# A change to a kernel

A Trainium2 kernel in Tile. Each change is traced through the code before it is run; then its result is given, and at the end why.

## The inputs

From the reference program:

~~~python
D_MODEL = 1024
BATCH = 1
SEQ = 1024
DEPTH = 2
GRID_W = 64
CTX_LEN = 256
N_EVEN = (DEPTH + 1) // 2
N_ODD = DEPTH // 2
D_FF = 4 * D_MODEL
N_MOD = 6
EPS = 1e-6
F32 = jnp.float32
MLA_HEADS = 8
MLA_NOPE = 64
MLA_ROPE = 32
MLA_V = 64
MLA_QK = MLA_NOPE + MLA_ROPE
MLA_Q_RANK = 3 * D_MODEL // 8
MLA_KV_RANK = D_MODEL // 4
ROPE_THETA = 10000.0
Q_BLOCK = 128
GLA_HEADS = 4
GLA_DK = 64
GLA_DV = 128
GLA_GATE_RANK = 16
GLA_GATE_NORM = 16.0
GLA_CHUNK = 64
GDN_HEADS = 8
GDN_DK = 64
GDN_DV = 128
GDN_CONV = 3
GDN_CHUNK = 64
EVEN_SPLITS = (MLA_Q_RANK, MLA_KV_RANK, MLA_ROPE,
               GLA_HEADS * GLA_DK, GLA_HEADS * GLA_DK, GLA_HEADS * GLA_DV, GLA_HEADS * GLA_DV,
               2 * GLA_GATE_RANK)
EVEN_IN = 2240
MIX_WIDTH = MLA_HEADS * MLA_V + GLA_HEADS * GLA_DV
GDN_QKV = 2 * GDN_HEADS * GDN_DK + GDN_HEADS * GDN_DV
ODD_SPLITS = (GDN_QKV, GDN_HEADS * GDN_DV, 2 * GDN_HEADS, 2 * GDN_HEADS)
ODD_IN = 3104
GDN_WIDTH = GDN_HEADS * GDN_DV
def setup_inputs(seed: int = 0) -> dict:
    key = jax.random.key(seed)
    ks = iter(jax.random.split(key, 40))
    nrm = lambda shape, scale: jax.random.normal(next(ks), shape, F32) * scale
    gain = lambda shape: 1.0 + 0.05 * jax.random.normal(next(ks), shape, F32)
    d = D_MODEL
    dt = jnp.exp(jax.random.uniform(next(ks), (N_ODD, 2, GDN_HEADS), F32, np.log(1e-3), np.log(1e-1)))
    return {
        "x": nrm((BATCH, SEQ, d), 1.0),
        "c": nrm((BATCH, d), 1.0),
        "ctx": nrm((BATCH, CTX_LEN, d), 1.0),
        "c_ctx": nrm((d,), 1.0),
        "ada_w": nrm((DEPTH, d, N_MOD * d), 0.5 * d ** -0.5),
        "ada_b": nrm((DEPTH, N_MOD * d), 0.02),
        "norm1_w": gain((DEPTH, d)),
        "norm2_w": gain((DEPTH, d)),
        "mlp_w1": nrm((DEPTH, d, D_FF), d ** -0.5),
        "mlp_w2": nrm((DEPTH, D_FF, d), D_FF ** -0.5),
        "even_w_in": nrm((N_EVEN, d, EVEN_IN), d ** -0.5),
        "mla_q_norm": gain((N_EVEN, MLA_Q_RANK)),
        "mla_w_uq": nrm((N_EVEN, MLA_Q_RANK, MLA_HEADS * MLA_QK), MLA_Q_RANK ** -0.5),
        "mla_kv_norm": gain((N_EVEN, MLA_KV_RANK)),
        "mla_w_ukv": nrm((N_EVEN, MLA_KV_RANK, MLA_HEADS * (MLA_NOPE + MLA_V)), MLA_KV_RANK ** -0.5),
        "gla_gate_up": nrm((N_EVEN, 2, GLA_GATE_RANK, GLA_HEADS * GLA_DK), GLA_GATE_RANK ** -0.5),
        "gla_gate_bias": nrm((N_EVEN, 2, GLA_HEADS * GLA_DK), 0.1),
        "gla_o_norm": gain((N_EVEN, GLA_DV)),
        "even_w_out": nrm((N_EVEN, MIX_WIDTH, d), MIX_WIDTH ** -0.5),
        "gdn_w_in": nrm((N_ODD, d, ODD_IN), d ** -0.5),
        "gdn_conv_w": nrm((N_ODD, GDN_CONV, GDN_QKV), GDN_CONV ** -0.5),
        "gdn_a_log": jnp.log(jax.random.uniform(next(ks), (N_ODD, 2, GDN_HEADS), F32, 1.0, 16.0)),
        "gdn_dt_bias": dt + jnp.log(-jnp.expm1(-dt)),
        "gdn_o_norm": gain((N_ODD, GDN_DV)),
        "gdn_w_out": nrm((N_ODD, GDN_WIDTH, d), GDN_WIDTH ** -0.5),
        "final_norm": gain((d,)),
    }
def setup_inputs(seed=0):
    import zlib
    import numpy as np
    out = dict(_drawn_inputs(seed))
    spreads = {}
    factors = {'ctx': 2.806,
     'c_ctx': 2.895,
     'mla_q_norm': 8.0,
     'mla_w_uq': 3.226,
     'mla_kv_norm': 8.0,
     'gla_gate_bias': 8.0,
     'gla_o_norm': 7.385,
     'gdn_o_norm': 27.253,
     'norm2_w': 3.581}
    for name, (base, spread) in spreads.items():
        noise = np.random.default_rng([zlib.crc32(name.encode()), seed]).standard_normal(out[name].shape)
        drawn = base * np.exp(spread * noise) if base else spread * noise
        out[name] = jnp.asarray(drawn.astype(out[name].dtype))
    for name, factor in factors.items():
        out[name] = (out[name] * factor).astype(out[name].dtype)
    return out
~~~

## The kernel

This version passes the check below. Parts that the changes do not touch are left out, as marked.

~~~python
from contextlib import ExitStack
import numpy as np
import concourse.bass as bass
import concourse.tile as tile
from concourse import mybir
from concourse._compat import with_exitstack
F32 = mybir.dt.float32
F32R = mybir.dt.float32r
I32 = mybir.dt.int32
AF = mybir.ActivationFunctionType
ALU = mybir.AluOpType
AX = mybir.AxisListType
PSUM = bass.MemoryType.PSUM
DRAM = bass.MemoryType.DRAM
D = 1024
KD = D // 128
LAT = 1024
CTX = 256
T = LAT + CTX
NT = T // 128
NTL = LAT // 128
# ... lines 22 to 24 left out
BLOCKS = [(0, 512), (512, 512), (1024, 256)]
# ... lines 26 to 28 left out
def hybrid_backbone(ctx: ExitStack, tc: tile.TileContext, a, out, taps=None):
    nc = tc.nc
    taps = taps or {}
    V, S, G, PE = nc.vector, nc.scalar, nc.gpsimd, nc.tensor
    def pool(stack, name, bufs=1, **kw):
        return stack.enter_context(tc.tile_pool(name=name, bufs=bufs, reuse_waits="tile", **kw))
# ... lines 35 to 48 left out
    def pump(us):
        for it in list(lanes):
            gen, w = it
            t = us * w
            while t > 0:
# ... lines 54 to 58 left out
                if d is None:
# ... lines 60 to 64 left out
    def complete(gen):
        run(gen)
        lanes[:] = [it for it in lanes if it[0] is not gen]
    def run(gen):
        while True:
            try:
                next(gen)
            except StopIteration as e:
                return e.value
    def lane(gen, weight=1.0, front=False):
        lanes.insert(0 if front else len(lanes), (gen, weight))
        return gen
    cc = const.tile([128, KD, 2], F32, name="cc")
    nc.sync.dma_start(out=cc, in_=a["cc"])
    ident = const.tile([128, 128], F32, name="ident")
    nc.sync.dma_start(out=ident, in_=a["ident"])
    ones = const.tile([128, 1], F32, name="ones")
    V.memset(ones, 1.0)
    nw = const.tile([128, 5, KD], F32, name="nw")
# ... lines 84 to 86 left out
    sc = const.tile([128, KD, 2], F32, name="sc")
    S.activation(out=sc, in_=cc, func=AF.Silu)
    S.preload_act_table_set("natural_log_exp_and_others")
    mod = [modp.tile([128, 48, 2], F32, name=f"mod{l}") for l in range(2)]
    A1 = [modp.tile([128, KD, 2], F32, name=f"A1{l}") for l in range(2)]
    A2 = [modp.tile([128, KD, 2], F32, name=f"A2{l}") for l in range(2)]
    def ada_lane(l, mods, cols, wpool, accpool, ppool, ptag, wait=1):
        nj = cols // 128
        for m in mods:
            for u in range(m * D // cols, (m + 1) * D // cols):
                acc = [accpool.tile([128, cols], F32, name=f"acc{c}") for c in range(2)]
                for k in range(KD):
                    w = wpool.tile([128, cols], F32, name="adaw", tag="adaw")
                    nc.sync.dma_start(out=w, in_=a["adaw"][l, k * 128:(k + 1) * 128, u * cols:(u + 1) * cols])
                    for c in range(2):
                        if k == 0:
                            V.tensor_scalar(out=acc[c], in0=w, scalar1=sc[:, k, c:c + 1], scalar2=None, op0=ALU.mult)
                        else:
                            V.scalar_tensor_tensor(out=acc[c], in0=w, scalar=sc[:, k, c:c + 1], in1=acc[c], op0=ALU.mult, op1=ALU.add)
                        yield 0.1 + cols / 960
                for _ in range(wait):
                    yield None
                pt = ppool.tile([128, nj, 2], F32, name="adat", tag=ptag)
                for j in range(nj):
                    for c in range(2):
                        PE.matmul(pt[:, j, c:c + 1], acc[c][:, j * 128:(j + 1) * 128], ones, start=True, stop=True)
                us = slice(u * nj, (u + 1) * nj)
                V.tensor_tensor(out=mod[l][:, us, :], in0=pt, in1=adab[:, l, us].unsqueeze(2).to_broadcast([128, nj, 2]), op=ALU.add)
# ... lines 115 to 132 stand in the diff
            ada_scales(0, 0, slice(4 * half, 4 * half + 4))
    def ada_scales(l, which, ks=slice(0, KD)):
        dst, nrow, m = ((A1[l], l, 1), (A2[l], 2 + l, 4))[which]
        for c in range(2):
            V.scalar_tensor_tensor(out=dst[:, ks, c], in0=mod[l][:, m * 8 + ks.start:m * 8 + ks.stop, c], scalar=1.0, in1=nw[:, nrow, ks],
                                   op0=ALU.add, op1=ALU.mult)
    def split(src, hi, lo, lo_eng, hi_scale=None):
        if hi_scale is None:
            S.copy(out=hi, in_=src)
        else:
            S.activation(out=hi, in_=src, func=AF.Copy, scale=hi_scale)
        lo_eng.tensor_tensor(out=lo, in0=src, in1=hi.bitcast(F32), op=ALU.subtract)
    def load_w(src, wp, n=1024, wbufs=None, eng=None, sp=None):
        st = (sp or wp).tile([128, n], F32, name="wst", tag="wst", **({"bufs": wbufs} if wbufs else {}))
        nc.sync.dma_start(out=st, in_=src)
        hi = wp.tile([128, n], F32R, name="whi", tag="whi")
        lo = wp.tile([128, n], F32R, name="wlo", tag="wlo")
        split(st, hi, lo, eng or G)
        return hi, lo
    def mm3(ps, hi_w, lo_w, hi_x, lo_x, first, last):
        PE.matmul(ps, hi_w, hi_x, start=first, stop=False)
        PE.matmul(ps, hi_w, lo_x, start=False, stop=False)
        PE.matmul(ps, lo_w, hi_x, start=False, stop=last)
    def group(ps, n, nk, w, x, rate, every=1e9):
        t = 0.0
        for k in range(nk):
            mm3(ps[:, :n], *w(k), *x(k), k == 0, k == nk - 1)
# ... lines 160 to 163 left out
    def colk(w, k, m=None):
        return tuple(x[:, k * 128:(k + 1) * 128] for x in w)
# ... lines 166 to 169 left out
        V.tensor_scalar(out=m, in0=ssq, scalar1=-0.5 / (dim * g2), scalar2=-0.5 * EPS / g2, op0=ALU.mult, op1=ALU.add)
        V.tensor_scalar(out=s0, in0=m.bitcast(I32), scalar1=-0.5, scalar2=1597463007.0 - 2.0 ** 22 - 2.0 ** 30, op0=ALU.mult, op1=ALU.add)
        V.tensor_scalar(out=m2, in0=m, scalar1=3.375, scalar2=None, op0=ALU.mult)
        r = s0.bitcast(F32)
        V.tensor_tensor(out=t, in0=r, in1=r, op=ALU.mult)
        V.tensor_tensor(out=t, in0=t, in1=m, op=ALU.mult)
        V.scalar_tensor_tensor(out=t, in0=t, scalar=5.0 / 3.0, in1=t, op0=ALU.add, op1=ALU.mult)
        V.scalar_tensor_tensor(out=y, in0=t, scalar=1.25, in1=r, op0=ALU.add, op1=ALU.mult)
        V.tensor_tensor(out=t, in0=y, in1=y, op=ALU.mult)
        V.tensor_tensor(out=t, in0=t, in1=m2, op=ALU.mult)
        V.scalar_tensor_tensor(out=y, in0=t, scalar=2.25, in1=y, op0=ALU.add, op1=ALU.mult)
        return y
    def rsqrt_pool(p, ssq, n, dim):
        m, t, u, y = (p.tile([128, n], F32, name=x, tag=x) for x in ("rp_m", "rp_t", "rp_u", "rp_y"))
        s0 = p.tile([128, n], I32, name="rp_s", tag="rp_s")
        G.tensor_scalar(out=m, in0=ssq, scalar1=-0.5 / dim, scalar2=-0.5 * EPS, op0=ALU.mult, op1=ALU.add)
        G.tensor_scalar(out=s0, in0=m.bitcast(I32), scalar1=-0.5, scalar2=1597463007.0 - 2.0 ** 22 - 2.0 ** 30, op0=ALU.mult, op1=ALU.add)
        r = s0.bitcast(F32)
        for _ in range(3):
# ... lines 189 to 194 left out
    def stat_lane(hs, c0, n, tp, small, pp, ptag, dim, inc=False, engs=(V, G)):
        acc = []
        for i, h in enumerate(hs):
            sq = tp.tile([128, 512], F32, name="sq", tag="t")
            S.activation(out=sq[:, :n], in_=h[:, c0:c0 + n], func=AF.Square)
            if len(acc) < (1 if inc else 2) or (inc and i == len(hs) - 1):
                acc.append(sq)
            else:
                x = acc[0 if inc else i % 2]
                engs[i % 2].tensor_tensor(out=x[:, :n], in0=x[:, :n], in1=sq[:, :n], op=ALU.add)
            yield 0.4
        for _ in range(2 if inc else 1):
            yield None
        nt = n // 128
        st = pp.tile([128, 512], F32, name="st", tag=ptag)
        last = None
        for t in range(nt):
            for i, x in enumerate(acc):
                last = after(PE.matmul(st[:, t:t + 1], x[:, t * 128:(t + 1) * 128], ones, start=(i == 0), stop=(i == len(acc) - 1)), last)
        r = rsqrt_small(small, st[:, :nt], nt, dim)
        yield 1.2
        return r
    def spread(r, nt, pp, ptag):
        rb = pp.tile([128, 512], F32, name="rb", tag=ptag)
# ... lines 219 to 224 left out
    def norm_lane(hs, c0, n, A, B, dst, tp, small, pp, ptag, r=None, inc=False, rb=None, ks=range(KD)):
# ... lines 226 to 229 left out
        if rb is None:
            rb = spread(r, n // 128, pp, ptag)
# ... lines 232 to 245 left out
    class Act:
# ... lines 247 to 252 left out
        def at(self, k, c0, n):
            b = max(x for x in self.t if x <= c0)
            return tuple(self.t[b][i][k][:, c0 - b:c0 - b + n] for i in (1, 2))
# ... lines 256 to 268 left out
    small_t = keep.tile([128, T], F32, name="small_t")
    cq = [keep.tile([128, T], F32, name=f"cq{i}") for i in range(3)]
    ckv = [keep.tile([128, T], F32, name=f"ckv{i}") for i in range(2)]
# ... lines 272 to 276 left out
    ADAW = 1.3
    gla = {}
    def gla_gates(g):
        for h in range(4):
# ... lines 281 to 285 left out
                ps = g.pp.tile([128, 512], F32, name="ps", tag="p")
# ... lines 287 to 324 left out
            for t0 in (0, 4, 8):
                m = min(4, NT - t0)
                pt = g.pp.tile([128, 4, 128], F32, name="pt", tag="p")
# ... lines 328 to 411 left out
    def gla_tail(g, h, o, ssq):
        r = rsqrt_small(g.sm, ssq, NT, 128)
        V.tensor_tensor(out=o, in0=o, in1=r.unsqueeze(2).to_broadcast([128, NT, 128]), op=ALU.mult)
# ... lines 415 to 418 left out
        for (c0, n) in BLOCKS:
            gs = g.sb.tile([128, 512], F32, name="gs", tag="gtb", bufs=3)
            nc.sync.dma_start(out=gs[:, :n], in_=d_gs[h][:, c0:c0 + n])
            pt = g.pp.tile([128, 512], F32, name="pt", tag="p")
            for i in range(n // 128):
                PE.transpose(pt[:, i * 128:(i + 1) * 128], o[:, c0 // 128 + i, :], ident)
            V.scalar_tensor_tensor(out=gs[:, :n], in0=pt[:, :n], scalar=g.on, in1=gs[:, :n], op0=ALU.mult, op1=ALU.mult)
# ... lines 426 to 430 left out
    def gla_start():
# ... lines 432 to 435 left out
        g.pp = pool(gst, "gpp", 4, space=PSUM, side="right")
# ... lines 437 to 448 left out
        lane(gla_gates(g), 2.0)
        lane(gla_main(g), 2.0)
    with ExitStack() as e1:
        ap_ = pool(e1, "a0")
        a0 = Act()
        a0.add(ap_, "a0", BLOCKS)
        wp = pool(e1, "w0", 2)
        pp = pool(e1, "pp1", 4, space=PSUM)
        def dense0(chunks, blocks, rate=0.6, every=1e9, between=None, ws=None):
            ws = ws or [load_w(a["ewT"][m], wp) for m, _ in chunks]
            for b, (c0, n) in enumerate(blocks):
                for w, (_, dst) in zip(ws, chunks):
                    ps = pp.tile([128, 512], F32, name="ps", tag="p")
                    group(ps, n, KD, lambda k: colk(w, k), lambda k: a0.at(k, c0, n), rate, every)
                    dst(c0, n, ps)
                if between:
                    between(b)
        evp = pool(e1, "evd", 2)
        def to_dram(dst, func=None):
            def f(c0, n, ps):
                t = evp.tile([128, 512], F32, name="evt", tag="evt")
                if func is None:
# ... lines 471 to 475 left out
        def to_sb(dst):
            return lambda c0, n, ps: S.copy(out=dst[:, c0:c0 + n], in_=ps[:, :n])
        with ExitStack() as e2:
            xp = pool(e2, "x0")
            tmp = pool(e2, "tmp0", 5)
            small = pool(e2, "sm0", 2)
            xs = [xp.tile([128, T], F32, name=f"x{k}") for k in range(KD)]
            def load_x(b):
                c0, n = BLOCKS[b]
                for k in range(KD):
                    nc.sync.dma_start(out=xs[k][:, c0:c0 + n], in_=a["xT"][k * 128:(k + 1) * 128, c0:c0 + n])
            def norm0(b, **kw):
                c0, n = BLOCKS[b]
                return norm_lane(xs, c0, n, A1[0], mod[0][:, 0:8, :], lambda k: a0.at(k, c0, n), tmp, small, pp, "p", **kw)
            c0, n = BLOCKS[0]
# ... lines 491 to 523 stand in the diff
            dense0(first, BLOCKS[2:], 0.8, 1.6, None, ws0)
        with ExitStack() as e2:
            aw = pool(e2, "aw1", 5, side="right")
            ac = pool(e2, "ac1", 2, side="right")
            ada = lane(ada_lane(0, (2, 3, 4), 512, aw, ac, pp, "p", 2), ADAW)
            wn = pool(e2, "wn0", 1)
            def dense_N(dst):
                his, los = [], []
                for q in range(4):
                    st = wp.tile([128, 1024], F32, name="wst", tag="wst")
# ... lines 534 to 536 left out
                    split(st, hi.rearrange("p a b -> p (a b)"), lo.rearrange("p a b -> p (a b)"), G)
                    his.append(hi)
                    los.append(lo)
                for t in range(NT):
                    ps = pp.tile([128, 512], F32, name="ps", tag="p")
                    for k in range(KD):
                        hx, lx = a0.at(k, t * 128, 128)
# ... lines 544 to 546 left out
                        PE.matmul(ps, lx, hw, start=False, stop=(k == KD - 1))
                    dst(t, ps)
                    pump(4.5)
            dense0([(2, to_dram(d_gq[1]))], BLOCKS, 0.9)
            dense0([(4, to_dram(d_gk[1]))], BLOCKS, 0.9)
            def gv_out(t, ps):
                v = evp.tile([128, 512], F32, name="evt", tag="evt")
                S.copy(out=v, in_=ps)
                nc.sync.dma_start(out=d_gv[t * 128:(t + 1) * 128, :], in_=v)
            dense_N(gv_out)
            complete(ada)
# ... lines 558 to 561 left out
            st = pp.tile([128, 512], F32, name="ps", tag="p")
# ... lines 563 to 570 left out
        def latent_lane(j, hs, w0, dim):
# ... lines 572 to 575 left out
            for (c0, n) in BLOCKS:
                rb = pp.tile([128, 512], F32, name="ps", tag="p")
                for t in range(n // 128):
                    PE.matmul(rb[:, t * 128:(t + 1) * 128], r[:, c0 // 128 + t:c0 // 128 + t + 1].to_broadcast([128, 128]), ident,
                              start=True, stop=True)
                for i, x in enumerate(hs):
                    xb = x[:, c0:c0 + n]
                    V.scalar_tensor_tensor(out=xb, in0=xb, scalar=mn_w[:, w0 + i:w0 + i + 1], in1=rb[:, :n], op0=ALU.mult, op1=ALU.mult)
                    yield 0.6
        def latent(j, i, hs):
            def f(c0, n, ps):
                S.copy(out=hs[i][:, c0:c0 + n], in_=ps[:, :n])
                sq = evp.tile([128, 512], F32, name="evt", tag="evt")
                S.activation(out=sq[:, :n], in_=ps[:, :n], func=AF.Square)
                lane(lat_stat(j, i, c0, n, sq), front=True)
            dense0([((5, 8)[j] + i, f)], BLOCKS, 0.8, 1.6)
            if i == len(hs) - 1:
                pump(0.1)
                pump(0.1)
                lane(latent_lane(j, hs, (0, 3)[j], (384, 256)[j]))
        for i in range(4):
            dense0([(10 + i, to_dram(d_gs[i], AF.Silu))], BLOCKS, 0.8, 1.6)
            gla["gs", i] = True
            for j, c, hs in (((1, 0, ckv),), ((1, 1, ckv),), ((0, 0, cq), (0, 1, cq), (0, 2, cq)), ())[i]:
                latent(j, c, hs)
    if "gq" in taps:
        for nm, dd in (("gq", d_gq), ("gk", d_gk)):
# ... lines 603 to 614 stand in the diff
            ps = pp.tile([128, 512], F32, name="S", tag=tag)
            for k in range(kt):
                mm3(ps[:, :n], hi[:, k * 128:(k + 1) * 128], lo[:, k * 128:(k + 1) * 128],
                    xh[k][:, c0:c0 + n], xl[k][:, c0:c0 + n], k == 0, k == kt - 1)
            yield c0, n, ps[:, :n]
    with ExitStack() as e2:
        rp = pool(e2, "rope")
        cosT = rp.tile([128, LAT], F32, name="cosT")
        sinT = rp.tile([128, LAT], F32, name="sinT")
        nc.scalar.dma_start(out=cosT, in_=a["cosT"])
# ... lines 625 to 635 stand in the diff
            if c0 < LAT:
                V.tensor_tensor(out=kp, in0=small_t[0:32, cs], in1=cosT[0:32, cs], op=ALU.mult)
                V.tensor_tensor(out=k2, in0=small_t[32:64, cs], in1=sinT[32:64, cs], op=ALU.mult)
                G.tensor_tensor(out=kp, in0=kp, in1=k2, op=ALU.add)
            else:
                G.tensor_copy(out=kp, in_=small_t[0:32, cs])
            kph, kpl = (tmp.tile([32, 512], F32R, name=x, bufs=1)[:, :n] for x in ("kph", "kpl"))
            split(kp, kph, kpl, G)
            G.dma_start(out=d_kp[0][:, cs], in_=kph)
            G.dma_start(out=d_kp[1][:, cs], in_=kpl)
        for t in range(NT):
            ps = pp.tile([128, 512], F32, name="pv", tag="p")
            x0 = slice(t * 128, (t + 1) * 128)
            for k in range(2):
                wvh, wvl = wv[k]
                PE.matmul(ps, ckh[k][:, x0], wvh, start=(k == 0), stop=False)
# ... lines 652 to 658 stand in the diff
            wpe = [load_w(a["uq"][4 + g + 2 * i], wp, 384, eng=V) for i in range(2)]
            for (c0, n, p1), (_, _, p2) in zip(*(proj(0, "uq", 3, cqh, cql, w, pp, "p") for w in wpe)):
                pef = tmp.tile([128, 512], F32, name="pef")
                pes = tmp.tile([128, 512], F32, name="pes")
                peh = tmp.tile([128, 512], F32R, name="peh")
                pel = tmp.tile([128, 512], F32R, name="pel")
                if c0 < LAT:
                    V.tensor_tensor(out=pef[:, :n], in0=p1, in1=cosT[:, c0:c0 + n], op=ALU.mult)
                    V.tensor_tensor(out=pes[:, :n], in0=p2, in1=sinT[:, c0:c0 + n], op=ALU.mult)
                    V.tensor_tensor(out=pef[:, :n], in0=pef[:, :n], in1=pes[:, :n], op=ALU.add)
                else:
                    S.copy(out=pef[:, :n], in_=p1)
                S.activation(out=peh[:, :n], in_=pef[:, :n], func=AF.Copy, scale=MLA_SCALE)
# ... lines 672 to 680 left out
    at = pool(ea, "at", side="right")
    Kh = [at.tile([97, T], F32R, name=f"Kh{i}") for i in range(3)]
    Kl = [at.tile([97, T], F32R, name=f"Kl{i}") for i in range(3)]
    Qh = [[at.tile([97, n], F32R, name=f"Qh{i}_{c0}") for c0, n in BLOCKS] for i in range(3)]
    Ql = [[at.tile([97, n], F32R, name=f"Ql{i}_{c0}") for c0, n in BLOCKS] for i in range(3)]
    Vh = [at.tile([128, NT, 128], F32R, name=f"Vh{i}") for i in range(3)]
    Vl = [at.tile([128, NT, 64], F32R, name=f"Vl{i}") for i in range(3)]
# ... lines 688 to 697 stand in the diff
    act1 = Act()
    act1_stack, elp = ExitStack(), ExitStack()
    mix = Act()
    lp, wm = [None, 2], [None]
    def stage_pools():
        apool = pool(act1_stack, "actA")
        mix.add(apool, "mx", BLOCKS[:1])
        wm[0] = pool(act1_stack, "wm", 3)
        lp[0] = pool(elp, "lo0", 3)
    def prep0(k, b, eng):
        c0, n = BLOCKS[b]
# ... lines 709 to 715 left out
        split(x[:, :n], *mix.at(k, c0, n), eng)
    with ExitStack() as e2:
        vp = pool(e2, "vp", 1, side="right")
        Pp = pool(e2, "Pp", 6, side="right")
        op_ = pool(e2, "op", 2, side="right")
        small = pool(e2, "sma", 4, side="right")
        ppS = pool(e2, "ppS", 5, space=PSUM)
        ppA = pool(e2, "ppA", 2, space=PSUM)
        ppR = pool(e2, "ppR", 1, space=PSUM)
        def pair_ops(m):
            sl = [(2 * m + i) % 3 for i in range(2)]
            wk, wq = load_w(a["ukvk"][m], wp, 256, eng=G if m else V), load_w(a["uq"][m], wp, 384, eng=G if m else V)
# ... lines 728 to 730 left out
            for c0, n, ps in proj(m, "ukvk", 2, ckh, ckl, wk, ppS, "S"):
                for i in range(2):
                    split(ps[64 * i:64 * i + 64, :], Kh[sl[i]][0:64, c0:c0 + n], Kl[sl[i]][0:64, c0:c0 + n], V)
                yield
            for b, (c0, n, ps) in enumerate(proj(m, "uq", 3, cqh, cql, wq, ppS, "S")):
                for i in range(2):
                    g, r0 = (2 * m + i) // 4, 32 * ((2 * m + i) % 4)
                    qh, ql = Qh[sl[i]][b], Ql[sl[i]][b]
                    S.activation(out=qh[0:64, :], in_=ps[64 * i:64 * i + 64, :], func=AF.Copy, scale=MLA_SCALE)
# ... lines 740 to 744 left out
            for i in range(2):
                x = vf[:, :, i * 64:(i + 1) * 64]
                split(x, Vh[sl[i]][:, :, 0:64], Vl[sl[i]], G)
            yield
        def max_ops(hd, b):
            c0, n = BLOCKS[b]
            kb = BLOCKS if b < 2 else BLOCKS[2:]
            qh, kh = Qh[hd % 3][b], Kh[hd % 3]
            mx = small.tile([128, 4, 3], F32, name="mx")
            mr = small.tile([128, 4], F32R, name="mr")
            for qt in range(n // 128):
                for j, (k0, kn_) in enumerate(kb):
                    ps = ppS.tile([128, 512], F32, name="M", tag="S")
                    PE.matmul(ps[:, :kn_], qh[0:96, qt * 128:(qt + 1) * 128], kh[0:96, k0:k0 + kn_], start=True, stop=True)
                    V.tensor_reduce(out=mx[:, qt, j:j + 1], in_=ps[:, :kn_], axis=AX.X, op=ALU.max)
                    yield
            V.tensor_reduce(out=mr[:, :n // 128], in_=mx[:, :n // 128, :len(kb)], axis=AX.X, op=ALU.max)
            yield
            pr = ppR.tile([128, 512], F32, name="pr")
            for qt in range(n // 128):
                PE.matmul(pr[:, qt * 128:(qt + 1) * 128], mr[:, qt:qt + 1].to_broadcast([128, 128]), identr, start=True, stop=True)
# ... lines 766 to 785 left out
        def rcp_ops(m, c0, n):
# ... lines 787 to 790 left out
            for _ in range(3):
                yield
            sq = small.tile([128, 8], F32, name="sq")
# ... lines 794 to 799 left out
        for hd in range(8):
            for b in range(3):
                ks = range(NT) if b < 2 else range(NTL, NT)
                steps += [(hd, b, j, j == NT - 1) for j in ks]
# ... lines 804 to 807 left out
        for _ in jobs:
            next(pj, None)
        jobs = []
        for hd, b, j, last in steps:
# ... lines 812 to 815 left out
            c0, n = BLOCKS[b]
            ps = ppS.tile([128, 512], F32, name="S", tag="S")
            ko = slice(j * 128, (j + 1) * 128)
            mm3(ps[:, :n], Kh[hd % 3][:, ko], Kl[hd % 3][:, ko], Qh[hd % 3][b], Ql[hd % 3][b], True, True)
# ... lines 820 to 823 left out
            if j % 2:
                S.copy(out=ph[:, :n], in_=P_[:, :n])
# ... lines 826 to 830 left out
            if (hd, b, j) == (6, 0, 0):
                el.close()
                stage_pools()
                stage = [4, 5, 6, 7, 0, 1, 2]
            if hd == 6 and b < 2 and j % 2 and stage:
                prep0(stage.pop(0), 0, G)
            if (hd, b, j) == (7, 1, 4):
                wo0 = [load_w(a["ewo"][0], wm[0], wbufs=2)]
# ... lines 839 to 843 left out
            for _ in range(2):
                if jobs and next(jobs[0], 1):
                    jobs.pop(0)
            pend.append((hd, b, j, last, ph, pl))
            if len(pend) > 4:
                pv(pend.pop(0))
        for st in pend:
            pv(st)
        for x in rcps:
            run(x)
    ea.close()
    elp.close()
    hp_stack = ExitStack()
    hp = pool(hp_stack, "hres", side="right")
# ... lines 858 to 869 stand in the diff
            stats = []
            todo = list(prep[i + 1]) if i + 1 < len(passes) else []
            cs = slice(blks[0][0], blks[-1][0] + blks[-1][1])
            for m in range(KD):
                for p0, t0, n in span:
# ... lines 875 to 881 stand in the diff
                    c = 0 if c0 < LAT else 1
                    V.scalar_tensor_tensor(out=h[m][:, c0:c0 + n], in0=ps[:, :n], scalar=mod[l][:, 16 + m, c:c + 1],
                                           in1=h[m][:, c0:c0 + n], op0=ALU.mult, op1=ALU.add)
                    if m == 0:
                        stats.append(stat_only(c0, h, c0, n, tp, rk, pn, "n", D))
                    st = stats[blks.index((c0, n))]
                    next(st)
                    if m == KD - 1:
                        lane(st)
                if m:
                    per = -(-len(todo) // (KD - m))
                    for f in todo[:per]:
                        f()
                    todo = todo[per:]
            for x in stats:
                complete(x)
            if i == 0:
                (c0, n), = blks
# ... lines 900 to 906 stand in the diff
            tp = pool(e1, "tmpr", 4 if then else 12)
            hpool = pool(e1, "hid", 4)
            small = pool(e1, "smm", 1)
            pp = pool(e1, "ppm", 3, space=PSUM)
            rate = 0.35
            def hidden(fs, between=None):
                ws = [load_w(a["w1"][l, f], wp, wbufs=2) for f in fs]
                ths = [(hpool.tile([128, ntok], F32R, name="th", tag="hh"), hpool.tile([128, ntok], F32R, name="tl", tag="hl")) for f in fs]
                for b, (c0, n) in enumerate(blocks):
                    for w, (th, tl) in zip(ws, ths):
                        ps = pp.tile([128, 512], F32, name="ps1", tag="p1")
                        group(ps, n, KD, lambda k: colk(w, k), lambda k: act.at(k, c0, n), 0.8 if between else rate, 1.6)
# ... lines 919 to 921 left out
                        split(r[:, :n], th[:, c0:c0 + n], tl[:, c0:c0 + n], V)
                    if between:
                        between(b)
                hid.extend(ths)
            hid = []
            nls = lanes_in(tp, small, pp, "p1")
            cur = [lane(nls.pop(0))] if nls else []
            def between(b):
                if cur:
                    complete(cur.pop())
# ... lines 932 to 937 stand in the diff
                if not last:
                    for f in range(done + len(hid), done + ng + groups[g + 1]):
                        hidden([f])
                w2 = [load_w(a["w2"][l, done + i], wp, wbufs=2) for i in range(ng)]
                if last and then:
                    then()
                its = [(m, b) for b in tail_blocks for m in range(KD)] if last else [(m, b) for m in range(KD) for b in blocks]
                for m, (c0, n) in its:
                    ps = pp.tile([128, 512], F32, name="ps2", tag="p2", bufs=4)
                    for i in range(ng):
                        th, tl = hid[i]
                        hi, lo = w2[i]
                        mm3(ps[:, :n], hi[:, m * 128:(m + 1) * 128], lo[:, m * 128:(m + 1) * 128],
# ... lines 951 to 954 left out
                    if last:
                        if m == 0:
                            tl_ = tail(tp, small, pp, "p1", c0, n)
                        if tl_:
                            next(tl_)
                            if m == KD - 1:
                                lane(tl_)
                    pump(ng * n / 800 * (0.6 if last else rate))
                del hid[:ng]
                done += ng
            drain()
    apool = pool(act1_stack, "actB")
    mix.add(apool, "mx", BLOCKS[2:])
    act1.add(apool, "m0", BLOCKS[:1])
    with ExitStack() as e1:
# ... lines 970 to 983 stand in the diff
        for k in range(KD):
            nc.sync.dma_start(out=taps["h1"][k], in_=h[k])
    with ExitStack() as e1:
# ... lines 987 to 1000 stand in the diff
    d_h = dram.tile([KD, 128, T], F32, name="d_h")
    d_X = [dram.tile([128, NC, 3, 64], F32, name=f"d_X{m}") for m in range(4)]
    d_v1 = [dram.tile([128, NC, 128], F32, name=f"d_v1{m}") for m in range(4)]
    d_YA = [dram.tile([2, 128, NC, 2, 64], F32, name=f"d_YA{m}") for m in range(4)]
    d_g1 = dram.tile([KD, 128, LAT], F32, name="d_g1")
    for k in range(KD):
        nc.sync.dma_start(out=d_h[k, :, :LAT], in_=h[k][:, :LAT])
    LATE = 3
    sx = ExitStack()
    e0 = ExitStack()
    with ExitStack() as e1:
        pp = pool(e1, "pp1d", 4, space=PSUM)
        def dense1(chunks, blocks, rate=0.75, every=1e9, between=None):
            ws = [w1s.pop() if w1s else load_w(a["owT"][m], wm[0], wbufs=2) for m, _ in chunks]
            for b, (c0, n) in enumerate(blocks):
                for w, (_, dst) in zip(ws, chunks):
                    ps = pp.tile([128, 512], F32, name="ps", tag="p")
                    group(ps, n, KD, lambda k: colk(w, k), lambda k: act1.at(k, c0, n), rate, every)
# ... lines 1019 to 1021 left out
        with ExitStack() as e2:
            kc = pool(e2, "kc")
            small = pool(e2, "smk", 2)
            cv = pool(e2, "cv", 2)
            ptp = pool(e2, "ptp", 4, space=PSUM)
# ... lines 1027 to 1029 left out
            nc.sync.dma_start(out=i2, in_=a["e2"])
# ... lines 1031 to 1037 left out
            def conv_out(m):
                y = cv.tile([128, T], F32, name="y")
                edge = small.tile([128, 1], F32, name="edge")
                def put(c0, n, ps):
                    S.activation(out=y[:, c0:c0 + n], in_=ps[:, :n], func=AF.Copy, scale=cw[:, m, 1:2])
                    if c0 == 0:
                        S.copy(out=edge, in_=ps[:, n - 1:n])
# ... lines 1045 to 1058 left out
            def qk_lane(y, nt, gain, m, key):
                yield None
                nat = cv.tile([128, NT, 128], F32, name="nat", tag="nat")
                ssq = small.tile([128, NT, 2], F32, name="ssq")
                for t0 in range(0, nt, 4):
                    n = min(4, nt - t0)
                    pt = ptp.tile([128, 4, 128], F32, name="pt", tag="t")
                    for i in range(n):
                        PE.transpose(pt[:, i, :], y[:, tok(t0 + i)], ident)
# ... lines 1068 to 1081 left out
                xT = cv.tile([128, T], F32, name="xT", bufs=1)
                for t0 in range(0, nt, 4):
                    n = min(4, nt - t0)
                    pt = ptp.tile([128, 4, 128], F32, name="pt", tag="t")
# ... lines 1086 to 1090 left out
            def v_lane(y, hh):
                yield None
                vn = cv.tile([128, NT, 128], F32, name="vn", tag="nat")
                for t0 in range(0, NT, 4):
                    n = min(4, NT - t0)
                    pt = ptp.tile([128, 4, 128], F32, name="pt", tag="t")
# ... lines 1097 to 1105 left out
            with ExitStack() as e3:
                tmp = pool(e3, "tmp1", 6)
                nl = [lane(norm_of(1, A1, 0, act1, *BLOCKS[1], (tmp, small, ptp, "t"), r=rstat[512]))]
# ... lines 1109 to 1211 left out
            def inv_lane():
                for m in sets:
# ... lines 1214 to 1233 left out
                    X = iv.tile([128, 32, 32], F32, name="X")
# ... lines 1235 to 1265 left out
            def inv_tail(m, Nv, U, Y):
# ... lines 1267 to 1269 left out
                for z in range(2):
                    pq = ptp.tile([128, 16, 32], F32, name="pq", tag="t")
# ... lines 1272 to 1335 left out
        def load_x(n=99):
            while xorder and xfree and n:
                n -= 1
                m, w = xorder.pop(0)
                b = xfree.pop(0)
                cs = slice(4 * w, 4 * w + 4)
                for hp_ in range(2):
                    rr = slice(64 * hp_, 64 * hp_ + 64)
                    for k in ((slice(0, 3),) if w < 4 else (0, 1)):
                        nc.sync.dma_start(out=b[0][rr, :, k, rr], in_=d_X[m][rr, cs, k, :])
                nc.sync.dma_start(out=b[1], in_=d_v1[m][:, cs, :])
                xwin[m, w] = b
# ... lines 1348 to 1372 left out
    mix = Act()
# ... lines 1374 to 1379 left out
    small = pool(op_stack, "sms", 2)
# ... lines 1381 to 1391 left out
    def prep1(m, g, gl, ptp):
# ... lines 1393 to 1397 left out
        pt = ptp.tile([128, 4, 128], F32, name="pt", tag="pt")
# ... lines 1399 to 1412 left out
    with ExitStack() as e1:
# ... lines 1414 to 1419 left out
        xfree.extend(xwindow(1, j, (G, G)) for j in range(2))
# ... lines 1421 to 1423 left out
        def scan_round(items, prev):
# ... lines 1425 to 1432 left out
            pq = [t[:, 0, :] for t in pb]
# ... lines 1434 to 1470 left out
                        V.scalar_tensor_tensor(out=S2, in0=it["S"], scalar=ge[it["s1"]], in1=pS[it["i"]], op0=ALU.mult, op1=ALU.add)
# ... lines 1472 to 1498 left out
        for m0 in (0, 2):
            sts = [[None, None], [None, None]]
# ... lines 1501 to 1551 left out
    def final_lane(tp, small, pp, ptag, c0, n):
        r = yield from stat_lane(h, c0, n, tp, small, pp, ptag, D, True, (G, G))
        rb = spread(r, n // 128, pp, ptag)
# ... lines 1555 to 1571 left out
def prep(inputs):
# ... lines 1573 to 1588 left out
    cq, ckv, kpe, gq, gk, gv, gg, gl = (w[:, o[i]:o[i + 1]] for i in range(8))
    sw = np.arange(32).reshape(2, 2, 8)[:, ::-1, :].reshape(-1)
    small = np.concatenate([kpe, kpe[:, sw], gl, np.zeros((D, 32), f)], 1)
# ... lines 1592 to 1645 left out
~~~

## The check

Each version is built for the chip and then run in the instruction-level simulator with its race detector on. The run must end, and the outputs must be finite and agree with the reference within bounds. A version can fail by a data race, a semaphore race, a deadlock, NaN or inf, wrong values, a read of memory that it has not written, or a refusal by the build. The simulator fills memory that was never written with NaN and refuses most reads of bytes that still belong to an earlier tile. Tile gives a tile its slot at its first write; tiles of one tag take their slots in the order in which the code first writes them, while other ready work may be reordered; a deadlock over slots is found when the kernel is built. The race detector takes semaphore waits and drains, with what follows from them, as order. Queue order serves between TensorE's matmuls and transposes, except in the row-tile case below; on another engine it does not order a compute instruction's write after an earlier compute instruction's read, whatever the distance. It also counts as data races, when nothing orders them, two engines on one PSUM bank and 32-partition quadrant, reads included; two matmuls from different row tiles of one tiling mode into one bank and quadrant; and two Pool instructions in which different Q7 cores both read or both write the same 16 partitions, the cores being counted from each operand's start partition. A wait on an engine's compute instruction covers its earlier compute instructions. Most reads of SBUF or PSUM bytes last written under another tensor's name are refused, padding included.

## Change 1, to the kernel above

~~~diff
--- before.py
+++ after.py
@@ -115,18 +115,27 @@
             for which, src in ((0, 1), (1, 4)):
                 if m == src:
                     ada_scales(l, which)
-    def ada_first(m, half, wpool, ypool, ppool):
+    def ada_load(m, half, ws):
+        u = 2 * m + half
+        for k in range(KD):
+            c = u * 512
+            for w in ws[k]:
+                nc.sync.dma_start(out=w, in_=a["adaw"][0, k * 128:(k + 1) * 128, c:c + w.shape[1]])
+                c += w.shape[1]
+    def ada_first(m, half, ws, sel, ypool, ppool):
         u = 2 * m + half
         py = ppool.tile([128, 512], F32, name="py", tag="q")
         for k in range(KD):
-            w = wpool.tile([128, 512], F32, name="adaw", tag="adaw")
-            nc.sync.dma_start(out=w, in_=a["adaw"][0, k * 128:(k + 1) * 128, u * 512:(u + 1) * 512])
-            PE.matmul(py[:2], sc[:, k, :], w, start=(k == 0), stop=(k == KD - 1))
+            z = 32 * (k % 4)
+            c = 0
+            for w in ws[k]:
+                PE.matmul(py[z:z + 32, c:c + w.shape[1]], sel[1][:, k, :], w, start=(k < 4), stop=(k >= 4 and w is ws[k][-1]), tile_position=(0, z))
+                c += w.shape[1]
         y = ypool.tile([128, 512], F32, name="evt", tag="evt")
-        V.tensor_copy(out=y[:2], in_=py[:2])
+        V.tensor_copy(out=y, in_=py)
         pt = ppool.tile([128, 4, 2], F32, name="adat", tag="q")
         for j in range(4):
-            PE.matmul(pt[:, j, :], y[:2, j * 128:(j + 1) * 128], ident[:2, :2], start=True, stop=True)
+            PE.matmul(pt[:, j, :], y[:, j * 128:(j + 1) * 128], sel[0], start=True, stop=True)
         us = slice(u * 4, u * 4 + 4)
         V.tensor_tensor(out=mod[0][:, us, :], in0=pt, in1=adab[:, 0, us].unsqueeze(2).to_broadcast([128, 4, 2]), op=ALU.add)
         if m == 1:
@@ -491,33 +500,45 @@
             first = [(0, to_sb(small_t)), (1, to_dram(d_gq[0])), (3, to_dram(d_gk[0]))]
             pq = pool(e2, "ppq", 3, space=PSUM)
             e3 = ExitStack()
-            aw = pool(e3, "aw0", 6)
-            ada_first(1, 0, aw, evp, pq)
+            wx = pool(e2, "wx", 1)
+            sx = pool(e3, "sx")
+            sel = (sx.tile([128, 2], F32, name="sel"), sx.tile([128, KD, 32], F32, name="scz"))
+            V.tensor_reduce(out=sel[0], in_=ident.rearrange("p (g c) -> p c g", c=32)[:, 0:2, :], axis=AX.X, op=ALU.add)
+            V.memset(sel[1], 0.0)
+            V.tensor_copy(out=sel[1][:, :, 0:2], in_=sc)
+            late = [[x[:, j * 512:(j + 1) * 512]] for x in cq + ckv + [small_t] for j in range(2)]
+            late += [[xs[k][:, 1024:], xs[k + 1][:, 1024:]] for k in range(0, KD, 2)]
+            late = [late[:8], late[8:]]
             load_x(0)
-            ada_first(0, 0, aw, evp, pq)
+            ada_load(1, 0, late[0])
+            ada_first(1, 0, late[0], sel, evp, pq)
+            ws0 = [load_w(a["ewT"][m], wp) for m in (0, 1)]
+            ada_load(0, 0, late[1])
+            ws0.append(load_w(a["ewT"][3], wx))
             r0 = run(stat_lane(xs, c0, n, tmp, small, pq, "q", D))
             rb = spread(r0, n // 128, pp, "p")
-            ws0 = [load_w(a["ewT"][m], p) for m, p in ((0, wp), (1, wp))]
-            pss = [pp.tile([128, 512], F32, name="ps", tag="p") for _ in range(2)]
+            ada_first(0, 0, late[1], sel, evp, pq)
+            ada_load(1, 1, late[0])
+            ada_load(0, 1, late[1])
+            load_x(1)
+            load_x(2)
+            pss = [pp.tile([128, 512], F32, name="ps", tag="p") for _ in range(3)]
             for half in range(2):
+                ks = range(4 * half, 4 * half + 4)
                 if half:
-                    ada_first(1, 1, aw, evp, pq)
-                    load_x(1)
-                    ada_first(0, 1, aw, evp, pq)
-                    load_x(2)
-                    r1 = run(stat_lane(xs, 512, 512, tmp, small, pq, "q", D))
-                run(norm0(0, rb=rb, ks=range(4 * half, 4 * half + 4)))
-                for k in range(4 * half, 4 * half + 4):
-                    for w, ps in zip(ws0, pss):
-                        mm3(ps[:, :n], *colk(w, k), *a0.at(k, c0, n), k == 0, k == KD - 1)
+                    ada_first(1, 1, late[0], sel, evp, pq)
+                    ada_first(0, 1, late[1], sel, evp, pq)
+                run(norm0(0, rb=rb, ks=ks))
+                for ms in ((0, 1), (2,)):
+                    for k in ks:
+                        for m in ms:
+                            mm3(pss[m][:, :n], *colk(ws0[m], k), *a0.at(k, c0, n), k == 0, k == KD - 1)
+                    if half and 0 in ms:
+                        r1 = run(stat_lane(xs, 512, 512, tmp, small, pq, "q", D))
             e3.close()
-            wx = pool(e2, "wx", 1)
-            ws0.append(load_w(a["ewT"][3], wx))
             for (_, dst), ps in zip(first, pss):
                 dst(c0, n, ps)
-            nl = lane(norm0(1, r=r1))
-            dense0(first[2:], BLOCKS[:1], 0.8, 1.6, None, ws0[2:])
-            complete(nl)
+            complete(lane(norm0(1, r=r1)))
             lane(norm0(2))
             dense0(first, BLOCKS[1:2], 0.8, 1.6, None, ws0)
             drain()
@@ -603,12 +624,12 @@
             for i in range(2):
                 nc.sync.dma_start(out=taps[nm][i], in_=dd[i])
     el = ExitStack()
+    wp = pool(el, "wa", 3)
     hip = pool(el, "hip")
+    ckh = [hip.tile([128, T], F32R, name=f"ckh{i}") for i in range(2)]
+    ckl = [hip.tile([128, T], F32R, name=f"ckl{i}") for i in range(2)]
     cqh = [hip.tile([128, T], F32R, name=f"cqh{i}") for i in range(3)]
-    ckh = [hip.tile([128, T], F32R, name=f"ckh{i}") for i in range(2)]
     cql = [hip.tile([128, T], F32R, name=f"cql{i}") for i in range(3)]
-    ckl = [hip.tile([128, T], F32R, name=f"ckl{i}") for i in range(2)]
-    wp = pool(el, "wa", 2)
     def proj(m, nm, kt, xh, xl, w, pp, tag):
         hi, lo = w
         for (c0, n) in BLOCKS:
@@ -625,11 +646,19 @@
         nc.scalar.dma_start(out=sinT, in_=a["sinT"])
         tmp = pool(e2, "tmpq", 2)
         pp = pool(e2, "ppq", 4, space=PSUM)
-        wv = [load_w(a["ukvv"][:, k * 512:(k + 1) * 512], wp, 512) for k in range(2)]
-        for hs, hh, hl in ((ckv, ckh, ckl), (cq, cqh, cql)):
-            for (c0, n) in BLOCKS:
-                for i, x in enumerate(hs):
-                    split(x[:, c0:c0 + n], hh[i][:, c0:c0 + n], hl[i][:, c0:c0 + n], (V, G)[i % 2])
+        sts = []
+        for k in range(2):
+            sts.append(wp.tile([128, 512], F32, name="wst", tag="wst"))
+            nc.sync.dma_start(out=sts[k], in_=a["ukvv"][:, k * 512:(k + 1) * 512])
+        wv = []
+        for (c0, n) in BLOCKS:
+            for i, x in enumerate(ckv):
+                split(x[:, c0:c0 + n], ckh[i][:, c0:c0 + n], ckl[i][:, c0:c0 + n], V if c0 else (V, G)[i % 2])
+            if not c0:
+                for k in range(2):
+                    wv.append(tuple(wp.tile([128, 512], F32R, name=x, tag=x) for x in ("whi", "wlo")))
+                    split(sts[k], *wv[k], (V, G)[k])
+        later = [(cq[i][:, c0:c0 + n], cqh[i][:, c0:c0 + n], cql[i][:, c0:c0 + n], (V, G)[i % 2]) for c0, n in BLOCKS for i in range(3)]
         for (c0, n) in BLOCKS:
             cs = slice(c0, c0 + n)
             kp, k2 = (tmp.tile([32, 512], F32, name=x, bufs=1)[:, :n] for x in ("kp", "k2"))
@@ -652,7 +681,12 @@
                 PE.matmul(ps, ckh[k][:, x0], wvl, start=False, stop=False)
                 PE.matmul(ps, ckl[k][:, x0], wvh, start=False, stop=(k == 1))
             vo = tmp.tile([128, 512], F32, name="vo")
-            S.copy(out=vo, in_=ps)
+            if t % 2:
+                S.copy(out=vo, in_=ps)
+            else:
+                V.tensor_copy(out=vo, in_=ps)
+            if later:
+                split(*later.pop(0))
             nc.sync.dma_start(out=d_v[t * 128:(t + 1) * 128, :], in_=vo)
             pump(1.3)
         for g in range(2):
@@ -688,10 +722,10 @@
     identr = at.tile([128, 128], F32R, name="identr")
     S.copy(out=identr, in_=ident)
     for i in range(3):
-        S.copy(out=Kh[i][96:97, :], in_=ident[96:97, 96:97].to_broadcast([1, T]))
+        G.tensor_copy(out=Kh[i][96:97, :], in_=ident[96:97, 96:97].to_broadcast([1, T]))
         S.activation(out=Kl[i][96:97, :], in_=ident[96:97, 96:97].to_broadcast([1, T]), func=AF.Copy, scale=0.0)
         for q in Ql[i]:
-            S.activation(out=q[96:97, :], in_=ident[96:97, 96:97].to_broadcast([1, q.shape[1]]), func=AF.Copy, scale=0.0)
+            G.tensor_copy(out=q[96:97, :], in_=ident[96:97, 0:1].to_broadcast([1, q.shape[1]]))
         V.tensor_copy(out=Vh[i][:, :, 64:128], in_=ones.unsqueeze(1).to_broadcast([128, NT, 64]))
         G.dma_start(out=Kh[i][64:96, :], in_=d_kp[0])
         G.dma_start(out=Kl[i][64:96, :], in_=d_kp[1])
@@ -858,12 +892,12 @@
     h = [hp.tile([128, T], F32, name=f"h{k}") for k in range(KD)]
     def norm_of(l, A, row, act, c0, n, pools, **kw):
         return norm_lane(h, c0, n, A[l], mod[l][:, row:row + 8, :], lambda k: act.at(k, c0, n), *pools, **kw)
-    def out_proj(l, wname, passes, mix, prep, base, act, add, stack, wp, w, span, sp=None):
+    def out_proj(l, wname, passes, mix, prep, base, act, add, stack, wp, w, span, sp=None, eng=None):
         ws = list(w)
         tp = pool(stack, "to", 5)
         small = pool(stack, "smo", 1)
         pp = pool(stack, "ppo", 3, space=PSUM)
-        pn = pool(stack, "ppn", 2, space=PSUM)
+        pn = pool(stack, "ppn", 3, space=PSUM)
         for f in prep[0]:
             f()
         for i, blks in enumerate(passes):
@@ -875,7 +909,7 @@
                     if cs.start <= p0 < cs.stop:
                         nc.scalar.dma_start(out=h[m][:, p0:p0 + n], in_=base(m)[:, t0:t0 + n])
             for m in range(KD):
-                w = ws.pop(0) if ws else load_w(a[wname][m], wp, wbufs=2, sp=sp)
+                w = ws.pop(0) if ws else load_w(a[wname][m], wp, wbufs=2, sp=sp, eng=eng)
                 for (c0, n) in blks:
                     ps = pp.tile([128, 512], F32, name="ps", tag="p")
                     group(ps, n, KD, lambda k: colk(w, k), lambda k: mix.at(k, c0, n), 0.6, 1.6)
@@ -900,7 +934,7 @@
                 add()
                 nl = lane(norm_of(l, A2, 24, act, c0, n, (tp, small, pn, "n"), r=rstat[c0]))
         complete(nl)
-    def mlp(l, blocks, tail_blocks, act, lanes_in, tail, wp, then=None):
+    def mlp(l, blocks, tail_blocks, act, lanes_in, tail, wp, then=None, begun=None):
         groups = [2] * 16 if then else [2] * 14 + [1, 3]
         ntok = blocks[-1][0] + blocks[-1][1]
         with ExitStack() as e1:
@@ -932,6 +966,8 @@
                 if nls:
                     cur.append(lane(nls.pop(0)))
             hidden(range(3), between)
+            if begun:
+                begun()
             done = 0
             for g, ng in enumerate(groups):
                 last = g == len(groups) - 1
@@ -970,14 +1006,9 @@
         mp = pool(e1, "mixT")
         mix.add(mp, "mx", BLOCKS[1:2])
         lp[:] = pool(e1, "lo", 2), 1
-        aw = pool(e1, "aw5", 2)
-        ac = pool(e1, "ac5", 1)
-        pa_ = pool(e1, "ppa5", 1, space=PSUM)
-        ada = lane(ada_lane(0, (5,), 256, aw, ac, pa_, "a", 4), 0.5)
         out_proj(0, "ewo", [BLOCKS[:1], BLOCKS[1:]], mix,
                  [[], [lambda k=k, b=b: prep0(k, b, G if k % 2 else V) for b in (1, 2) for k in range(KD)]],
-                 lambda m: a["xT"][m * 128:(m + 1) * 128, :], act1, lambda: None, e1, wm[0], wo0, [(0, 0, 512), (512, 512, T - 512)])
-        complete(ada)
+                 lambda m: a["xT"][m * 128:(m + 1) * 128, :], act1, lambda: None, e1, wm[0], wo0, [(0, 0, 512), (512, 512, T - 512)], eng=V)
     act1.t[512] = mix.t[0]
     act1.t[LAT] = mix.t[LAT]
     if "h1" in taps:
@@ -987,14 +1018,17 @@
         aw = pool(e1, "aw2", 2)
         ac = pool(e1, "ac2", 1)
         pa_ = pool(e1, "ppa2", 1, space=PSUM)
-        lane(ada_lane(1, range(6), 256, aw, ac, pa_, "a", 4), 0.6)
+        ada5 = lane(ada_lane(0, (5,), 256, aw, ac, pa_, "a", 4), 0.8)
         def tail0(tp, small, pp, tag, c0, n):
             if c0 == 0:
                 return norm_of(1, A1, 0, act1, c0, n, (tp, small, pp, tag), inc=True)
             return stat_only(c0, h, c0, n, tp, rk, pp, tag, D) if c0 < LAT else None
+        def ada1():
+            complete(ada5)
+            lane(ada_lane(1, range(6), 256, aw, ac, pa_, "a", 4), 0.6)
         w1s = []
         mlp(0, BLOCKS, BLOCKS, act1, lambda *p: [norm_of(0, A2, 24, act1, c0, n, p, r=rstat[c0]) for c0, n in BLOCKS[1:]], tail0,
-            wm[0], lambda: w1s.append(load_w(a["owT"][0], wm[0], wbufs=2)))
+            wm[0], lambda: w1s.append(load_w(a["owT"][0], wm[0], wbufs=2)), ada1)
     if "h2" in taps:
         for k in range(KD):
             nc.sync.dma_start(out=taps["h2"][k], in_=h[k])
~~~

### Trace

1. Hunks in order.
- `ada_first` is split. `ada_load(m, half, ws)` sends eight row blocks of `adaw` into caller-given views. `ada_first` now runs column-tiled matmuls into `py` (tag "q"), copies 128 rows, and folds them with `sel[0]`.
- Front end: pools `wx` and `sx`, `sel`, the `late` views over `cq`, `ckv`, `small_t` and `xs[k][:, 1024:]`, moved loads, three `pss` tiles.
- `wa` gets 3 bufs and moves ahead of `hip`. The `hip` tiles are reordered.
- The `ukvv` loads are staged in `sts`, the ckv splits come first, and the cq splits are queued in `later`.
- `vo` alternates S and V; a `later` item is popped per `t`.
- `Kh` row 96 and `Ql` row 96 are written by G.
- `out_proj`: `ppn` 2 to 3, new `eng`.
- `mlp`: `begun`. `ada_lane(0, (5,))` moves from the out_proj stage into the mlp stage, with `ppa5`, `aw5` and `ac5` removed.

2. `late`, by hand. `cq + ckv + [small_t]` is six tiles of width T = 1280. With j in 0, 1 it gives 12 views of 512: cq0 at 0,1; cq1 at 2,3; cq2 at 4,5; ckv0 at 6,7; ckv1 at 8,9; small_t at 10,11. Four pairs `[xs[k][:, 1024:], xs[k+1][:, 1024:]]` for k = 0, 2, 4, 6 follow at 12 to 15, two views of 256 each. So `late[0]` is 0..7 and `late[1]` is 8..15. `late[1][0..3]` are ckv1 and small_t; `late[1][4..7]` are the xs pairs. In `ada_load`, `c` starts at u*512 and steps by 512, or by 256 twice. All 512 columns are covered in both cases.

3. Column-tiled matmul. For k = 0..7, z = 0, 32, 64, 96, 0, 32, 64, 96. The stationary operand `sel[1][:, k, :]` is [128, 32], the output is `py[z:z + 32]`, and the position (0, z) matches the output's start partition. Could one `start` erase another group's partial sum? `start=(k < 4)` fires once per quadrant. The Trainium skill's PSUM page says the clear covers the bank by the quadrants written, so four quadrants do not disturb each other. The split views occur only at k >= 4, where start is False, and their columns have already been set by k - 4. All column tiles share row tile 0. This closes.

4. Fold. `ident.rearrange("p (g c) -> p c g", c=32)[:, 0:2, :]` reduced over g gives 1 where p % 32 == c, for c = 0, 1. Rows 32g + c of `py` hold partial sums; the other rows are products with the zeros of `V.memset(sel[1], 0.0)`. All of `py` is therefore written before `V.tensor_copy(out=y, in_=py)`. The fold's [128, 128] by [128, 2] product into `pt[:, j, :]` is the full sum.

5. Lifetime of the borrowed views: who last wrote them before each read? The traced order is:
 - `load_x(0)`: xs columns 0..511.
 - `ada_load(1, 0, late[0])`, then `ada_first(1, 0, late[0], ...)`. Good.
 - `ada_load(0, 0, late[1])`: writes ckv1, small_t and xs columns 1024..1279.
 - `ada_first(0, 0, late[1], ...)`: reads them. Nothing in between touches them; `stat_lane(xs, c0, n, ...)` has c0 = 0, n = 512. Good.
 - `ada_load(1, 1, late[0])`, `ada_load(0, 1, late[1])`: refill.
 - `load_x(1)`: xs columns 512..1023, outside the views.
 - `load_x(2)`: BLOCKS[2] = (1024, 256), so `xs[k][:, c0:c0 + n]` for k = 0..7 is exactly columns 1024..1279 of all eight tiles.
 - At half = 1: `ada_first(1, 1, late[0], ...)`, then `ada_first(0, 1, late[1], ...)`.

6. Does `load_x(2)` really precede the last reader? Its call stands before `pss = [...]` and before `for half in range(2)`; the reader stands inside the loop under `if half:`. Tile takes dependencies from the traced order. The write by `load_x(2)` is ordered after the write by `ada_load(0, 1, late[1])`, since both write those bytes, and the matmul read is ordered after `load_x(2)`. Thus for k = 4..7 the moving operand in `ada_first(0, 1)` holds the context columns of `xT`, not rows 512..1023 of `adaw`. The names and bytes are valid and written, and every pair is ordered, so neither a race nor an unwritten read arises here.

7. Effect. u = 1, so `us` = slice(4, 8) of `mod[0]`: the shift of m = 0 for feature blocks 4..7. Half of its contraction multiplies `sc` by ctx, drawn with scale 1 and factor 2.806, instead of weights of scale 0.5/32, about 0.016. The shift is then wrong by tens. `norm0` takes `mod[0][:, 0:8, :]` as B, so `a0` blocks 4..7 are wrong for the latent and context tokens, and the even layer's projections consume them. Everything stays finite. The moved block loads replace the former order, in which `load_x(2)` followed `ada_first(0, 1, ...)`.

8. Slots in the front end. `pp` tag "p" has 4 bufs: `rb` plus three `pss`. The next request is in `norm0(1)`, after the last read of `rb` in half 1 and after the `dst` calls that read `pss`. `ws0` uses two wp slots and one in `wx`. The net growth is about the 1 KiB of `sx`; the totals cannot be formed.

9. `wa`: `sts` takes two of three "wst" slots, and `wv` two of three "whi"/"wlo". `wv` is appended in the first trip (c0 = 0), before its use. ckv is fully split before the V loop. `later` holds 9 items and the t loop has 10 trips, so cq is split before the `wpe` projections. The space for the third slot cannot be summed from the printed lines.

10. Row 96: `ident[96:97, 96:97]` is 1 and `ident[96:97, 0:1]` is 0, so the values are kept. Both operands start at partition 96 and lie in SBUF, which Pool may access.

11. `out_proj`: in the first stage 3 + 3 banks replace 3 + 2 + 1. The other call's banks are left out. `ada5` writes `mod[0]` blocks 40..47. `begun` calls `complete(ada5)` after the first hidden groups and before the group loop that produces the MLP output. Its pools `aw2`, `ac2`, `pa_` are then shared in sequence with the layer 1 lane. This closes.

12. Weighing. The overwrite in steps 5 to 7 is certain on every schedule, because Tile enforces the traced order. Space in `wa` and in the second out_proj is possible but unshown. The forecast is a finished run with finite but wrong outputs, the shift of the upper half of the features being computed from context data.

Verdict before the run: it gives wrong values (chance of passing: 3 in 100).

### Result

The version produced NaN or inf.

~~~text
NonfiniteError: dt.float32@gab_1695_set:[[1280, 128], [1, 1280]]_acted has 17418 nonfinite elements, 10.631103515625%
~~~

## Trying a fix

Steps 5 to 7 found the overwrite; only step 7's "Everything stays finite" fails. The 17418 nonfinite elements of `gab_1695_set`, 10.63 percent of 1280 × 128, are likely `gla_gates` exponentials overflowing on that shift. `load_x(2)` must follow `ada_first(0, 1, ...)`; the other borrowed views are refilled after their readers.

~~~diff
--- before.py
+++ after.py
@@ -522,5 +522,4 @@
             ada_load(0, 1, late[1])
             load_x(1)
-            load_x(2)
             pss = [pp.tile([128, 512], F32, name="ps", tag="p") for _ in range(3)]
             for half in range(2):
@@ -529,4 +528,5 @@
                     ada_first(1, 1, late[0], sel, evp, pq)
                     ada_first(0, 1, late[1], sel, evp, pq)
+                    load_x(2)
                 run(norm0(0, rb=rb, ks=ks))
                 for ms in ((0, 1), (2,)):
~~~

The matmuls of `ada_first(0, 1, ...)` now read the `adaw` rows, and `load_x(2)` waits for them before it puts the context columns in place, ahead of `norm0(2)`. No tile or slot is added, and the loads waited for stand earlier on the same queue, so no cycle arises. What remains is a fault that the early stop hid, such as one in the Pool reads and writes at row 96. Such a fault seems less likely. Chance of passing: 86 in 100.

The patched version passed the check.

The run confirms that moving `load_x(2)` suffices; the patched version was not run on a chip. It cures the fault and gives up the early issue of the context loads. "only step 7's" is false: step 12 also forecast finite outputs. The overflow in `gla_gates` is a guess at left-out lines. The other hunks passed together; none was tested alone.

## Why change 1 failed

The rule that decides is Tile's: a reader gets the last write traced before it, so ordered accesses can still carry the wrong data. Before the change the weights had tiles of their own from `aw`, and `load_x(2)` was traced after `ada_first(0, 1, ...)`; borrowing the `xs` columns made that position binding. A chip, not run, would be harmed too: the semaphores enforce the wrong order of data.

The trace in hindsight. Steps 5 and 6 found the overwrite, and their order and column numbers hold. Step 7 went wrong with "Everything stays finite", having just put the shift off "by tens". The printed inputs give more: `c_ctx` is scaled by 2.895, so the context column of `sc` is larger still and its shift may pass a hundred. `S.preload_act_table_set("natural_log_exp_and_others")` suggests that exponentials and logarithms follow, and `gla_gates`, most of whose lines are left out, presumably consumes projections of `a0`. An fp32 exponential overflows near 88, so finiteness was open. Step 12 repeated the claim, and the verdict of wrong values rested on it. The doubts that step 12 left about space in `wa` and the second `out_proj` did not show: the patched version passed with both hunks in place.

To carry over. When weights are staged in parts of tiles that a later load fills, put each refill's trace position against the last reader of the staged bytes. Once garbage data is found to enter, carry its size through to the next operation that can overflow, such as an exponential, before calling the result finite.
